# A change to a kernel

A Trainium2 kernel in raw Bass. Each change is traced through the code before it is run; then its result is given, and at the end why.

## The inputs

From the reference program:

~~~python
D_MODEL = 2048
BATCH = 1
SEQ = 256
DEPTH = 1
POOL_WINDOWS = (2, 4, 8, 16)
POOL_GROUPS = 4
POOL_GROUP_DIM = D_MODEL // 16
POOL_WIDTH = POOL_GROUPS * POOL_GROUP_DIM
GDN_HEAD_DIM = 128
GDN_HEADS = (3 * D_MODEL // 8) // GDN_HEAD_DIM
GDN_WIDTH = GDN_HEADS * GDN_HEAD_DIM
GDN_CONV = 4
GDN_CHUNK = 64
LRU_BLOCK_DIM = 128
LRU_WIDTH = D_MODEL - POOL_WIDTH - GDN_WIDTH
LRU_BLOCKS = LRU_WIDTH // LRU_BLOCK_DIM
LRU_CONV = 4
LRU_C = 8.0
IN_SIZES = (POOL_WIDTH, GDN_WIDTH, GDN_WIDTH, GDN_WIDTH, GDN_WIDTH, GDN_HEADS, GDN_HEADS, LRU_WIDTH, LRU_WIDTH)
IN_COLS = POOL_WIDTH + 4 * GDN_WIDTH + 2 * GDN_HEADS + 2 * LRU_WIDTH
D_FF = 3 * D_MODEL
FFN_CONV = 3
EPS = 1e-6
DEPTH_2 = 2
CHUNK = 64
Q_BLOCK = 128
N_BRANCH = 3
BRANCH_WIDTH = D_MODEL // 2
A_NOPE = 128
A_ROPE = 64
A_V = 128
A_HEADS = BRANCH_WIDTH // A_V
A_Q_RANK = D_MODEL // 4
A_KV_RANK = D_MODEL // 8
A_ROPE_THETA = 10000.0
B_DK = 64
B_DV = 128
B_HEADS = BRANCH_WIDTH // B_DV
B_ROT = B_DK // 4
def setup_inputs(seed=0):
    out = dict(first_inputs(seed))
    for name, value in second_inputs(seed + 1).items():
        if name != "x":
            out[name + "_2"] = value
    return out
def setup_inputs(seed=0):
    import zlib
    import numpy as np
    out = dict(_drawn_inputs(seed))
    spreads = {}
    factors = {'norm1_w': 3.225,
     'pool_b': 8.0,
     'gdn_norm_w': 5.776,
     'lru_conv_b': 2.809,
     'lru_ba': 8.0,
     'lru_bx': 8.0,
     'norm2_w': 3.378,
     'g_pre_2': 4.1,
     'a_g_cq_2': 8.0,
     'a_g_ckv_2': 8.0,
     'a_g_q_2': 8.0,
     'a_g_k_2': 8.0,
     'b_g_q_2': 8.0,
     'b_g_k_2': 8.0,
     'b_g_sub_2': 8.0,
     'c_g_q_2': 8.0,
     'c_g_k_2': 8.0,
     'c_rel_bias_2': 4.687}
    for name, (base, spread) in spreads.items():
        noise = np.random.default_rng([zlib.crc32(name.encode()), seed]).standard_normal(out[name].shape)
        drawn = base * np.exp(spread * noise) if base else spread * noise
        out[name] = jnp.asarray(drawn.astype(out[name].dtype))
    for name, factor in factors.items():
        out[name] = (out[name] * factor).astype(out[name].dtype)
    return out
~~~

## The kernel

This version passes the check below. Parts that the changes do not touch are left out, as marked.

~~~python
from contextlib import ExitStack
import concourse.bass as bass
import numpy as np
from concourse import mybir
F32 = mybir.dt.float32
F32R = mybir.dt.float32r
ALU = mybir.AluOpType
ACT = mybir.ActivationFunctionType
LN_EXP = "natural_log_exp_and_others"
GELU_TANH = "gelu_apprx_tanh_and_others"
SIGMOID = "sigmoid_and_others"
P = 128
# ... lines 13 to 17 left out
UNIT = KT * P
NEG = -1e30
POOL_WINDOWS = (2, 4, 8, 16)
GH = 6
# ... lines 22 to 80 left out
def build_program(nc, t, out):
    with ExitStack() as ctx:
        S = Semaphores(nc)
# ... lines 84 to 103 left out
        bank = [ctx.enter_context(nc.psum_tensor(f"bank{i}", [P, 512], F32)) for i in range(2)]
# ... lines 105 to 113 left out
        def split_hi(act, n, b, cols=UNIT):
            at_least(act, f"raw_full{b}", 16 * n + 16)
            at_least(act, "unit_done", 4 * n + b - 1)
            for c in parts(cols):
                act.activation(w_hi[:, b % 2, c], raw[:, b, c], ACT.Copy).then_inc(S["hi_done"], 1)
# ... lines 119 to 123 left out
        def split_lo_part(dve, n, b, k, cols=UNIT):
            c = parts(cols)[k]
            dve.wait_ge(S["hi_done"], 8 * n + 2 * b + k + 1)
            dve.tensor_tensor(w_lo[:, b % 2, c], raw[:, b, c], w_hi[:, b % 2, c].bitcast(F32),
                              ALU.subtract).then_inc(S["lo_done"], 1)
        def split_lo(dve, n, b, cols=UNIT):
            for k in range(2):
                split_lo_part(dve, n, b, k, cols)
# ... lines 132 to 207 left out
def first_block(nc, t, ctx, S, g):
    sb, at_least = g["sb"], g["at_least"]
    load_unit, split_hi, split_hi_part, split_lo, split_lo_part, unit, unit_tiles, of = (
        g[k] for k in ("load_unit", "split_hi", "split_hi_part", "split_lo", "split_lo_part", "unit", "unit_tiles", "of"))
    x, h, ident, ones, eps = (g[k] for k in ("x", "h", "ident", "ones", "eps"))
    bank, m, shared, mixed = g["bank"], g["m"], g["shared"], g["mixed"]
# ... lines 214 to 217 left out
    with ExitStack() as scope:
# ... lines 219 to 231 left out
        beta, gate_g, gcum, bexpg, egd = (buf(n, [2, GH]) for n in ("beta", "gate_g", "gcum", "bexpg", "egd"))
# ... lines 233 to 265 left out
        pd, py = sig, pre
# ... lines 267 to 329 left out
        def _(act):
# ... lines 331 to 333 left out
            for c in range(4):
# ... lines 335 to 337 left out
                if c == 0:
                    split_hi(act, 0, 0)
# ... lines 340 to 354 left out
            def take(i, b):
                act.wait_ge(S["u_done"], 4 * i + b + 1)
                at_least(act, ("k_normed", "k_normed", "kv_tr")[b], i)
                act.activation(pre[:, b, :], sig[:, b, :], ACT.Copy,
                               scale=vec("gdn_conv", i * 12 + 4 * b + 3)).then_inc(S["tap0"], 1)
# ... lines 360 to 366 left out
            def squares(i):
                act.wait_ge(S["silu"], 4 * i + 2)
                act.activation(sq[:, :, :], pre[:, 0:2, :], ACT.Square).then_inc(S["qk_sq"], 1)
            def head_side(i):
                def side(k):
                    if k == "split":
                        split_hi_part(act, i, 1, 0)
                    elif k == 0:
                        split_hi_part(act, i, 1, 1)
                        sigmoid(i - 1, 3)
                    elif k == 1:
                        take(i, 0)
                        split_hi(act, i, 2)
                        activate(i, 0)
                        take(i, 1)
                        split_hi(act, i, 3)
                    elif k == 2:
                        activate(i, 1)
                        take(i, 2)
                        split_hi(act, i + 1, 0)
                    elif k == 3:
                        squares(i)
                        activate(i, 2)
                    else:
                        take_z(i)
                return side
            def pool_side(k):
                if k == "split":
                    split_hi_part(act, B_POOL, 1, 0)
                elif k == 0:
                    split_hi_part(act, B_POOL, 1, 1)
                    sigmoid(GH - 1, 3)
                elif k == 1:
                    split_hi(act, B_POOL, 2)
                    split_hi(act, B_POOL, 3)
                elif k == 2:
                    split_hi(act, B_POOL + 1, 0)
            def norm_factor(j):
                act.wait_ge(S["qk_ss"], j + 1)
                act.activation(rs[:, :, :], m[0][:, :].rearrange("p (k s) -> p k s", k=2), ACT.Ln,
                               bias=eps[:, 0:1]).then_inc(S["qk_ln"], 1)
                act.wait_ge(S["qk_ln"], j + 1)
                act.activation(rs[:, :, :], rs[:, :, :], ACT.Exp, scale=-0.5).then_inc(S["qk_rs"], 1)
            def decay_rows(j):
                act.wait_ge(S["grow"], j + 1)
                act.activation(expg[:, :], m[2][:, 0:SEQ], ACT.Exp).then_inc(S["expg"], 1)
            def mix(j, side, more=True):
                side("split")
                act.wait_ge(S["dec"], 2 * j + 2)
                act.activation(dec[:, :], dec[:, :], ACT.Exp).then_inc(S["edec"], 1)
                side(0)
                act.wait_ge(S["kv_tr"], j + 1)
                for k, (src, col) in enumerate(((0, egd), (0, bexpg), (2, beta))):
                    for p in range(2):
                        act.activation(kcols[:, 2 * k + p, :], m[1][:, (src + p) * P:(src + p + 1) * P], ACT.Copy,
                                       scale=col[:, p, bass.ds(j, 1)]).then_inc(S["kcols"], 1)
                act.wait_ge(S["t1_tr"], j + 1)
                act.activation(tu[:, 0, :, :], m[4][:, 0:SEQ].rearrange("p (k s) -> p k s", k=2), ACT.Copy).then_inc(S["t1"], 1)
                side(1)
                act.wait_ge(S["wu"], j + 1)
                act.activation(wu[:, :, :, :], m[1][:, :].rearrange("p (a k s) -> p a k s", a=2, k=2), ACT.Copy).then_inc(S["wu_sb"], 1)
                side(2)
                act.wait_ge(S["o_done"], j + 1)
                act.activation(osq[:, :], m[3][:, 0:SEQ], ACT.Square).then_inc(S["osq"], 1)
                act.wait_ge(S["oss"], j + 1)
                act.activation(ors[:, :], m[4][:, 0:SEQ], ACT.Ln, bias=eps[:, 0:1], scale=1.0 / P).then_inc(S["oln"], 1)
                act.wait_ge(S["oln"], j + 1)
                act.activation(ors[:, :], ors[:, :], ACT.Exp, scale=-0.5).then_inc(S["ors"], 1)
                side(3)
                if more:
                    norm_factor(j + 1)
                act.wait_ge(S["oz"], j + 1)
                act.activation(mixed[:, bass.ds(MIX_GDN + j, 1), 0:SEQ], oy[:, :].unsqueeze(1), ACT.Copy).then_inc(S["mix_hi"], 1)
                if more:
                    decay_rows(j + 1)
                side(4)
            for b in range(3):
                if b < 2:
                    split_hi(act, 0, b + 1)
                if b == 0:
                    first_factor()
                take(0, b)
                activate(0, b)
                if b == 1:
                    split_hi(act, 0, 3)
                    act.wait_ge(S["sp_abs"], 1)
                    act.activation(sp_e[:, :], sp_t[:, :], ACT.Exp).then_inc(S["sp_e"], 1)
# ... lines 454 to 468 stand in the diff
            def gates(i):
                act.preload_act_table_set(LN_EXP)
                for s in range(2):
                    act.wait_ge(S["gate_mm"], 2 * i + s + 1)
                    for k in range(2):
                        act.activation(lg[:, s, k, :], m[s][:, k * SEQ:(k + 1) * SEQ], ACT.Exp, scale=-1.0,
                                       bias=neg_b[:, bass.ds(k * LB + 2 * i + s, 1)]).then_inc(S["lru_ge"], 1)
            def decays(i):
                lg_f = lg[:, :, :, :]
                act.wait_ge(S["lru_g1"], i + 1)
                act.activation(lg_f, lg_f, ACT.Ln).then_inc(S["lru_gln"], 1)
                act.wait_ge(S["lru_gln"], i + 1)
                act.activation(lg_f, lg_f, ACT.Exp, scale=-1.0).then_inc(S["lru_g"], 1)
                act.wait_ge(S["lru_y_log"], 2 * i + 2)
                act.activation(la[:, :, :], ly[:, :, :], ACT.Exp, scale=-1.0).then_inc(S["lru_a"], 1)
                act.preload_act_table_set(GELU_TANH)
                act.activation(lt[:, :, :], ly[:, :, :], ACT.Tanh, scale=0.5).then_inc(S["lru_t"], 1)
                act.wait_ge(S["gr"], 2 * i + 2)
                act.activation(gr[:, :, :], gr[:, :, :], ACT.Gelu_apprx_tanh).then_inc(S["gr_gelu"], 1)
                act.wait_ge(S["lru_t"], i + 1)
                act.activation(lt[:, :, :], lt[:, :, :], ACT.Sqrt).then_inc(S["lru_m"], 1)
            def recur(i):
                act.wait_ge(S["lru_y"], i + 1)
                act.activation(mixed[:, bass.ds(MIX_LRU + 2 * i, 2), 0:SEQ], lh[:, :, :], ACT.Copy).then_inc(S["mix_hi"], 1)
            def blocks(i, mix):
                n = B_LRU + i
                for s in range(2):
                    blk = 2 * i + s
                    split_hi(act, n, 2 * s + 1)
                    if s == 0:
                        if mix:
                            gates(i - 1)
                    act.wait_ge(S["lru_u"], blk + 1)
                    at_least(act, "lru_b", i - 1)
                    act.activation(conv_of[i][:, s, :], lru_in[s], ACT.Identity, bias=vec("lru_cb", blk),
                                   scale=vec("lru_conv", blk * 4 + 3)).then_inc(S["ltap0"], 1)
                    if s == 0:
                        split_hi(act, n, 2)
                        if mix:
                            decays(i - 1)
                            recur(i - 1)
                    if s == 1:
                        split_hi(act, n + 1, 0)
                    if not mix and s == 0:
                        for b in range(4):
                            act.wait_ge(S["pool_y"], b + 1)
                            act.activation(mixed[:, MIX_POOL + b, 0:SEQ], py[:, b, :], ACT.Copy).then_inc(S["mix_hi"], 1)
            act.wait_ge(S["pool_d"], 4)
            blocks(0, False)
            act.wait_ge(S["mix_lo"], GH + 4)
            for i in range(1, LB // 2):
                blocks(i, True)
            gates(LB // 2 - 1)
            decays(LB // 2 - 1)
            recur(LB // 2 - 1)
            act.preload_act_table_set(LN_EXP)
            def way_out(i):
                for b in range(4):
                    split_hi(act, B_WOUT + i + (b + 1) // 4, (b + 1) % 4)
                    act.wait_ge(S[f"x_add{b % 2}"], 2 * i + b // 2 + 1)
                    square_tile(act, 0, 4 * i + b, b)
                    gained_hi(act, 1, 4 * i + b, vec("norm2", 4 * i + b))
            way_out(0)
            with act.Fori(1, 4) as i:
                way_out(i)
            factor_act(act, 2, 0, rn[:, :])
            act.wait_ge(S["pre_gain"], 1)
            def ffn_third(third, last):
                n0 = B_FFN + third * FFN_BODIES
                with act.Fori(0, 8) as i:
                    n = n0 + i
                    for s in range(2):
                        pair = third * 16 + 2 * i + s
                        split_hi(act, n, 2 * s + 1)
                        act.wait_ge(S["ff_u"], pair + 1)
                        act.wait_ge(S[f"ff_prod{s}"], third * 8 + i)
                        act.activation(fg[:, s, :], pre[:, s, :], ACT.Copy,
                                       scale=vec("ffn_conv", 3 * pair + 2)).then_inc(S["ftap0"], 1)
                        act.wait_ge(S["fconv"], 2 * pair + 2)
                        act.activation(fg[:, s, :], fg[:, s, :], ACT.Gelu_apprx_tanh).then_inc(S["ff_gelu"], 1)
                        if s == 0:
                            split_hi(act, n, 2)
                        else:
                            split_hi(act, n + 1, 0)
# ... lines 553 to 556 left out
                with act.Fori(0, 4) as i:
                    n = n0 + 8 + i
                    for b in range(4):
                        split_hi(act, n + (b + 1) // 4, (b + 1) % 4)
# ... lines 561 to 569 left out
        def _(dve):
            dve.wait_ge(S["v1_in"], 16)
            for k in range(KT):
                gained_lo(dve, 0, k, vec("norm1", k))
                if k == 3:
                    split_lo(dve, 0, 0)
            dve.tensor_tensor(vec("pre0"), vec("pre0"), vec("final"), ALU.mult).then_inc(S["pre_gain"], 1)
            dve.tensor_scalar(neg_b[:, :], v1[:, V1["lru_ba"][0]:V1["lru_ba"][0] + 2 * LB], -1.0, None, ALU.mult).then_inc(S["neg_b"], 1)
            def take(i, b):
                dve.wait_ge(S["unit_done"], 4 * i + b + 1)
                if isinstance(i, int) and i == 0:
                    dve.wait_ge(S["norm_r"], 2)
                at_least(dve, "silu", 4 * i if b == 3 else 4 * i + b - 3)
                scaled(dve, pre[:, 3, :] if b == 3 else sig[:, b, :], bank[b % 2]).then_inc(S["u_done"], 1)
# ... lines 584 to 593 left out
            def gate_columns(j):
                at_least(dve, "grow", j)
                for p in range(2):
                    dve.tensor_scalar(gb[:, p, :], ones, gate_g[:, p, bass.ds(j, 1)], None, ALU.mult).then_inc(S["gb"], 1)
                    dve.tensor_scalar(gb[:, 2 + p, :], ones, beta[:, p, bass.ds(j, 1)], None, ALU.mult).then_inc(S["gb"], 1)
            def head_side(i):
                def side(k):
                    if k == 0:
                        one_plus(i - 1, 3)
                        split_lo_part(dve, i, 1, 0)
                    elif k == "split":
                        split_lo_part(dve, i, 1, 1)
                    elif k == 1:
                        take(i, 0)
                    elif k == 2:
                        tap(i, 0, 1)
                    elif k == 3:
                        tap(i, 0, 2)
                        split_lo_part(dve, i, 2, 0)
                    elif k == 4:
                        tap(i, 0, 3)
                        split_lo_part(dve, i, 2, 1)
                    elif k == 5:
                        take(i, 1)
# ... lines 618 to 620 left out
                    elif k == 7:
                        tap(i, 1, 2)
                        split_lo_part(dve, i, 3, 0)
                    elif k == 8:
                        tap(i, 1, 3)
                        split_lo_part(dve, i, 3, 1)
                    elif k == 9:
                        one_plus(i, 1)
                        gate_columns(i)
                        take(i, 2)
# ... lines 631 to 635 left out
                    elif k == 12:
                        split_lo(dve, i + 1, 0)
                    elif k == 13:
                        one_plus(i, 2)
                    elif k == 14:
                        take(i, 3)
# ... lines 642 to 661 left out
            def pool_side(k):
                if k == 0:
                    one_plus(GH - 1, 3)
                    split_lo_part(dve, B_POOL, 1, 0)
                elif k == "split":
                    split_lo_part(dve, B_POOL, 1, 1)
# ... lines 668 to 671 left out
                elif k in (3, 4):
                    split_lo_part(dve, B_POOL, 2, k - 3)
# ... lines 674 to 677 left out
                elif k in (7, 8):
                    split_lo_part(dve, B_POOL, 3, k - 7)
# ... lines 680 to 683 left out
                elif k == 12:
                    split_lo(dve, B_POOL + 1, 0)
# ... lines 686 to 690 left out
            def qk_normed(j):
                dve.wait_ge(S["qk_rs"], j + 1)
                dve.scalar_tensor_tensor(q_t[:, :], pre[:, 0, :], float(P) ** -0.5, rs[:, 0, :], ALU.mult, ALU.mult).then_inc(S["q_normed"], 1)
                dve.tensor_tensor(k_t[:, :], pre[:, 1, :], rs[:, 1, :], ALU.mult).then_inc(S["k_normed"], 1)
            def mix(j, side, more=True):
# ... lines 696 to 720 left out
                side("split")
                side(1)
                for lev in range(5):
                    k = 5 * j + lev
                    dve.wait_ge(S["lx"], k + 1)
                    dve.tensor_tensor(xm[:, :, :], m[0][:, 0:SEQ].rearrange("p (k s) -> p k s", k=2),
                                      level[1 + lev].unsqueeze(1).broadcast_to([P, 2, P]), ALU.mult).then_inc(S["xm"], 1)
                    side(2 + lev)
                    dve.wait_ge(S["ltu"], k + 1)
                    dve.tensor_tensor(tu[:, :, :, :].rearrange(flat), tu[:, :, :, :].rearrange(flat), m[4][:, :],
                                      ALU.subtract).then_inc(S["tu"], 1)
                side(7)
                dve.wait_ge(S["wu_sb"], j + 1)
                for n in range(4):
                    r = slice(64 * (n % 2), 64 * (n % 2) + 64)
                    if n == 0:
                        dve.tensor_copy(vn[r, 0, :], wu[r, 1, 0, :]).then_inc(S["vn"], 1)
                    else:
                        dve.wait_ge(S["ws"], 3 * j + n)
                        dve.tensor_tensor(vn[r, n % 2, :], wu[r, 1, n // 2, :], m[2][r, 0:P], ALU.subtract).then_inc(S["vn"], 1)
                    side(8 + n)
                    if n < 3:
                        dve.wait_ge(S["ds"], 3 * j + n + 1)
                        if n == 0:
                            dve.tensor_copy(state[:, :], m[5][:, 0:P]).then_inc(S["state"], 1)
                        else:
                            dve.scalar_tensor_tensor(state[:, :], state[:, :], expg[:, GC * n + GC - 1:GC * n + GC],
                                                     m[5][:, 0:P], ALU.mult, ALU.add).then_inc(S["state"], 1)
                side(12)
                dve.wait_ge(S["ors"], j + 1)
                at_least(dve, "mix_hi", j)
                dve.scalar_tensor_tensor(oy[:, :], m[3][:, 0:SEQ], vec("gdn_norm"), ors[:, :], ALU.mult,
                                         ALU.mult).then_inc(S["oy"], 1)
                side(13)
                if more:
                    qk_normed(j + 1)
                dve.wait_ge(S["mix_hi"], j + 1)
                dve.tensor_tensor(mixed[:, bass.ds(MIX_GDN + j, 1), SEQ:2 * SEQ], oy[:, :].unsqueeze(1),
                                  mixed[:, bass.ds(MIX_GDN + j, 1), 0:SEQ].bitcast(F32), ALU.subtract).then_inc(S["mix_lo"], 1)
                side(14)
            step = [0]
            def chain(ins):
                step[0] += 1
                ins.then_inc(S["gate_step"], 1)
                dve.wait_ge(S["gate_step"], step[0])
            def gate_logs():
                dve.wait_ge(S["ab_tok"], 1)
                chain(dve.tensor_copy(ab_sb[:, :, :].rearrange("p k c -> p (k c)"), m[1][:, 0:24]))
                chain(dve.tensor_tensor(sp_x[:, 0:12].rearrange("p (k c) -> p k c", k=2), ab_sb[:, :, 0:GH],
                                        vec("dt_bias").rearrange("p (k c) -> p k c", k=2), ALU.add))
                chain(dve.tensor_scalar(sp_x[:, 12:18], vec("lru_lam"), -1.0, None, ALU.mult))
                chain(dve.tensor_scalar(sp_r[:, :], sp_x[:, :], -1.0, None, ALU.mult))
                dve.tensor_tensor(sp_t[:, :], sp_x[:, :], sp_r[:, :], ALU.min).then_inc(S["sp_abs"], 1)
                dve.wait_ge(S["sp_e"], 1)
                chain(dve.tensor_scalar(sp_t[:, :], sp_e[:, :], 2.0, None, ALU.add))
                chain(dve.reciprocal(sp_r[:, :], sp_t[:, :]))
                chain(dve.tensor_tensor(sp_z[:, :], sp_e[:, :], sp_r[:, :], ALU.mult))
                chain(dve.tensor_tensor(sp_t[:, :], sp_z[:, :], sp_z[:, :], ALU.mult))
                chain(dve.tensor_scalar(sp_r[:, :], sp_t[:, :], 1.0 / 19, None, ALU.mult))
                for k in (17, 15, 13, 11, 9, 7, 5, 3):
                    chain(dve.scalar_tensor_tensor(sp_r[:, :], sp_r[:, :], 1.0 / k, sp_t[:, :], ALU.add, ALU.mult))
                chain(dve.scalar_tensor_tensor(sp_r[:, :], sp_r[:, :], 1.0, sp_z[:, :], ALU.add, ALU.mult))
                chain(dve.tensor_scalar(sp_r[:, :], sp_r[:, :], 2.0, None, ALU.mult))
                chain(dve.scalar_tensor_tensor(sp[:, :], sp_x[:, :], 0.0, sp_r[:, :], ALU.max, ALU.add))
                chain(dve.tensor_scalar(sp[:, 12:18], sp[:, 12:18], LRU_C, None, ALU.mult))
                dve.wait_ge(S["a_exp"], 1)
                flat = gate_g[:, :, :].rearrange("p k c -> p (k c)")
                dve.scalar_tensor_tensor(flat, sp[:, 0:12], -1.0, na[:, :], ALU.mult, ALU.mult).then_inc(S["gate_g"], 1)
            for b in range(3):
                if b < 2:
                    split_lo(dve, 0, b + 1)
                if b == 0:
                    dve.wait_ge(S["ab_hi"], 1)
                    dve.tensor_tensor(ab_lo[:, :], w_ab, ab_hi[:, :].bitcast(F32), ALU.subtract).then_inc(S["ab_lo"], 1)
                take(0, b)
                for d in (1, 2, 3):
                    tap(0, b, d)
                one_plus(0, b)
                if b == 1:
                    dve.wait_ge(S["ab_mm"], 1)
# ... lines 801 to 814 stand in the diff
                              gcum[:, :, :].rearrange("p k c -> p (k c)"), ALU.subtract).then_inc(S["gd"], 1)
            dve.wait_ge(S["exp_gc"], 1)
            bex = bexpg[:, :, :].rearrange("p k c -> p (k c)")
            dve.tensor_tensor(bex, bex, bflat, ALU.mult).then_inc(S["bexpg"], 1)
# ... lines 819 to 826 stand in the diff
            def pooled():
                for b in range(4):
                    dve.wait_ge(S["pool_mm"], b + 1)
                    dve.tensor_scalar(py[:, b, :], m[b % 2][:, 0:SEQ], vec("pool_b", b), vec("pool_scale", b), ALU.add,
                                      ALU.mult).then_inc(S["pool_y"], 1)
                    dve.wait_ge(S["mix_hi"], GH + b + 1)
                    dve.tensor_tensor(mixed[:, MIX_POOL + b, SEQ:2 * SEQ], py[:, b, :], mixed[:, MIX_POOL + b, 0:SEQ].bitcast(F32),
                                      ALU.subtract).then_inc(S["mix_lo"], 1)
            def gates(i):
                dve.wait_ge(S["lru_ge"], 4 * i + 4)
                lg_f = lg[:, :, :, :].rearrange("p a k s -> p (a k s)")
                dve.tensor_scalar(lg_f, lg_f, 1e18, 1.0, ALU.min, ALU.add).then_inc(S["lru_g1"], 1)
            def decays(i):
                dve.wait_ge(S["lru_g"], i + 1)
                for s in range(2):
                    dve.tensor_scalar(ly[:, s, :], lg[:, s, 0, :], sp[:, bass.ds(12 + 2 * i + s, 1)], None, ALU.mult).then_inc(S["lru_y_log"], 1)
            def inputs(i):
                dve.wait_ge(S["lru_m"], i + 1)
                fl = "p k s -> p (k s)"
                dve.scalar_tensor_tensor(lt[:, :, :].rearrange(fl), la[:, :, :].rearrange(fl), 1.0, lt[:, :, :].rearrange(fl),
                                         ALU.add, ALU.mult).then_inc(S["lru_m2"], 1)
                dve.wait_ge(S["lru_m2"], i + 1)
                dve.memset(lt[:, :, 0:1], 1.0).then_inc(S["lru_m0"], 1)
                dve.wait_ge(S["lru_m0"], i + 1)
                dve.tensor_tensor(lg[:, :, 1, :], lg[:, :, 1, :], lt[:, :, :], ALU.mult).then_inc(S["lru_bi"], 1)
            def recur(i):
                dve.wait_ge(S["lru_b"], i + 1)
                at_least(dve, "mix_hi", GH + 4 + i)
                for s in range(2):
                    dve.tensor_tensor_scan(lh[:, s, :], la[:, s, :], lg[:, s, 1, :], 0.0, ALU.mult, ALU.add).then_inc(S["lru_h"], 1)
                dve.wait_ge(S["lru_h"], 2 * i + 2)
                dve.wait_ge(S["gr_gelu"], i + 1)
                dve.tensor_tensor(lh[:, :, :], lh[:, :, :], gr[:, :, :], ALU.mult).then_inc(S["lru_y"], 1)
                dve.wait_ge(S["mix_hi"], GH + 4 + i + 1)
                two = bass.ds(MIX_LRU + 2 * i, 2)
                dve.tensor_tensor(mixed[:, two, SEQ:2 * SEQ], lh[:, :, :], mixed[:, two, 0:SEQ].bitcast(F32),
                                  ALU.subtract).then_inc(S["mix_lo"], 1)
            def blocks(i, mix):
                n = B_LRU + i
                for s in range(2):
                    blk = 2 * i + s
                    split_lo(dve, n, 2 * s + 1)
                    if s == 0:
                        if mix:
                            gates(i - 1)
                    dve.wait_ge(S["unit_done"], 4 * n + 2 * s + 1)
                    at_least(dve, "lconv", 3 * blk - 3)
                    scaled(dve, lru_in[s], bank[0]).then_inc(S["lru_u"], 1)
                    dve.wait_ge(S["ltap0"], blk + 1)
                    for d in (1, 2, 3):
                        if d > 1:
                            dve.wait_ge(S["lconv"], 3 * blk + d - 1)
                        dve.scalar_tensor_tensor(conv_of[i][:, s, d:], lru_in[s][:, 0:SEQ - d], vec("lru_conv", blk * 4 + 3 - d),
                                                 conv_of[i][:, s, d:], ALU.mult, ALU.add).then_inc(S["lconv"], 1)
                    if s == 0:
                        split_lo(dve, n, 2)
                    if mix and s == 0:
                        decays(i - 1)
                        inputs(i - 1)
                        recur(i - 1)
                    if not mix and s == 0:
                        pooled()
                    dve.wait_ge(S["unit_done"], 4 * n + 2 * s + 2)
                    at_least(dve, "lru_y", i)
                    scaled(dve, gr[:, s, :], bank[1]).then_inc(S["gr"], 1)
                    if s == 1:
                        split_lo(dve, n + 1, 0)
            blocks(0, False)
            for i in range(1, LB // 2):
                blocks(i, True)
            gates(LB // 2 - 1)
            decays(LB // 2 - 1)
            inputs(LB // 2 - 1)
            recur(LB // 2 - 1)
            with dve.Fori(B_WOUT, B_FFN) as n:
                for b in range(4):
                    split_lo(dve, n + (b + 1) // 4, (b + 1) % 4)
                    dve.wait_ge(S["unit_done"], 4 * n + b + 1)
                    ft = bass.ds(4 * n + (b - 4 * B_WOUT), 1)
                    dve.tensor_tensor(x[:, ft, :], x[:, ft, :], bank[b % 2][:, 0:SEQ].unsqueeze(1), ALU.add).then_inc(S[f"x_add{b % 2}"], 1)
                    dve.wait_ge(S[f"x_add{b % 2}"], 2 * (n - B_WOUT) + b // 2 + 1)
                    gained_lo(dve, 1, 4 * n + (b - 4 * B_WOUT), vec("norm2", 4 * n + (b - 4 * B_WOUT)))
            dve.wait_ge(S["norm_r"], 4)
            def ffn_third(third, last):
                n0 = B_FFN + third * FFN_BODIES
                with dve.Fori(0, 8) as i:
                    n = n0 + i
                    for s in range(2):
                        pair = third * 16 + 2 * i + s
                        split_lo(dve, n, 2 * s + 1)
                        dve.wait_ge(S["unit_done"], 4 * n + 2 * s + 1)
                        dve.wait_ge(S["fconv"], 2 * pair)
                        scaled(dve, pre[:, s, :], bank[0]).then_inc(S["ff_u"], 1)
                        dve.wait_ge(S["ftap0"], pair + 1)
                        for d in (1, 2):
                            if d > 1:
                                dve.wait_ge(S["fconv"], 2 * pair + d - 1)
                            dve.scalar_tensor_tensor(fg[:, s, d:], pre[:, s, 0:SEQ - d], vec("ffn_conv", 3 * pair + 2 - d),
                                                     fg[:, s, d:], ALU.mult, ALU.add).then_inc(S["fconv"], 1)
                        if s == 0:
                            split_lo(dve, n, 2)
                        else:
                            split_lo(dve, n + 1, 0)
                        dve.wait_ge(S["unit_done"], 4 * n + 2 * s + 2)
                        dve.wait_ge(S[f"ff_prod{s}"], third * 8 + i)
                        scaled(dve, pre[:, 2 + s, :], bank[1]).then_inc(S["ff_v"], 1)
                        dve.wait_ge(S["ff_v"], pair + 1)
                        dve.wait_ge(S["ff_gelu"], pair + 1)
                        dve.wait_ge(S[f"ff_hi{s}"], third * 8 + i)
                        dve.tensor_tensor(fp[:, s, :], fg[:, s, :], pre[:, 2 + s, :], ALU.mult).then_inc(S[f"ff_prod{s}"], 1)
                        dve.wait_ge(S[f"ff_hi{s}"], third * 8 + i + 1)
                        ft = bass.ds(2 * i + s, 1)
                        dve.tensor_tensor(mixed[:, ft, SEQ:2 * SEQ], fp[:, s, :].unsqueeze(1), mixed[:, ft, 0:SEQ].bitcast(F32),
                                          ALU.subtract).then_inc(S["ff_lo"], 1)
                with dve.Fori(0, 4) as i:
                    n = n0 + 8 + i
                    for b in range(4):
                        split_lo(dve, n + (b + 1) // 4, (b + 1) % 4)
                        dve.wait_ge(S["unit_done"], 4 * n + b + 1)
                        ft = bass.ds(4 * i + b, 1)
                        dve.tensor_tensor(x[:, ft, :], x[:, ft, :], bank[b % 2][:, 0:SEQ].unsqueeze(1), ALU.add).then_inc(S[f"x_add{b % 2}"], 1)
                        if last:
                            dve.wait_ge(S[f"x_add{b % 2}"], (third + 1) * (KT // 2) + 2 * i + b // 2 + 1)
                            gained_lo(dve, 2, 4 * i + b, vec("pre0", 4 * i + b))
            with dve.Fori(0, THIRDS - 1) as third:
                ffn_third(third, False)
            ffn_third(THIRDS - 1, True)
        @block.tensor
        def _(pe):
            def tr(out_, in_):
                return pe.transpose(out_, in_, ident)
            def free(i, b):
                at_least(pe, "u_done", 4 * i + b - 1)
            def free_pool(i, b):
                if b < 2:
                    free(i, b)
                else:
                    pe.wait_ge(S["pool_u"], b - 1)
            def filler(n, free, first=0):
                at = [8 * first]
                def fill(pieces):
                    for _ in range(pieces):
                        b, k = at[0] // 8, at[0] % 8
                        if k == 0:
                            free(n, b)
                        unit_tiles(pe, n, b, of(h), bank[b % 2][:, 0:SEQ], 2 * k, 2 * k + 2)
                        at[0] += 1
                return fill
            def mix(j, fill):
                pe.wait_ge(S["qk_sq"], j + 1)
                at_least(pe, "xm", 5 * j)
                pe.matmul(m[0][:, :], ones, sq[:, :, :].rearrange("p k s -> p (k s)"), start=True, stop=True).then_inc(S["qk_ss"], 1)
                fill(2)
                pe.wait_ge(S["gb"], 4 * j + 4)
                at_least(pe, "vn", 4 * j)
                for p in range(2):
                    pe.matmul(m[2][:, p * P:(p + 1) * P], gb[:, p, :], upto, start=True, stop=True)
                for p in range(2):
                    mm = pe.matmul(m[2][:, SEQ + p * P:SEQ + (p + 1) * P], gb[:, 2 + p, :], ident, start=True, stop=True)
                mm.then_inc(S["grow"], 1)
# ... lines 987 to 992 stand in the diff
                for p in range(2):
                    mm = tr(m[1][:, (2 + p) * P:(3 + p) * P], pre[:, 2, p * P:(p + 1) * P])
                mm.then_inc(S["kv_tr"], 1)
                at_least(pe, "oy", j)
                for p in range(2):
                    c = slice(p * P, (p + 1) * P)
                    pe.matmul(m[3][:, c], k_t[:, c], k_t[:, c], start=True, stop=True)
                for p in range(2):
                    c = slice(p * P, (p + 1) * P)
                    mm = pe.matmul(m[3][:, SEQ + p * P:SEQ + (p + 1) * P], k_t[:, c], q_t[:, c], start=True, stop=True)
                mm.then_inc(S["kkq"], 1)
                fill(5)
                pe.wait_ge(S["u1"], j + 1)
                at_least(pe, "oln", j)
                for p in range(2):
                    mm = tr(m[4][:, p * P:(p + 1) * P], tu[:, 1, p, :])
                mm.then_inc(S["t1_tr"], 1)
                fill(1)
                pe.wait_ge(S["t1"], j + 1)
                for lev in range(5):
                    k = 5 * j + lev
                    at_least(pe, "tu", k)
                    for p in range(2):
                        mm = pe.matmul(m[0][:, p * P:(p + 1) * P], aa[:, 0, p, :], tu[:, 0, p, :], start=True, stop=True)
                    mm.then_inc(S["lx"], 1)
                    fill(1)
                    pe.wait_ge(S["xm"], k + 1)
                    for p in range(2):
                        pe.matmul(m[4][:, p * P:(p + 1) * P], tu[:, 1, p, :], xm[:, p, :], start=True, stop=True)
                    for p in range(2):
                        mm = pe.matmul(m[4][:, SEQ + p * P:SEQ + (p + 1) * P], xm[:, p, :], tu[:, 1, p, :], start=True, stop=True)
                    mm.then_inc(S["ltu"], 1)
                    fill(1)
                pe.wait_ge(S["tu"], 5 * j + 5)
                pe.wait_ge(S["kcols"], 6 * j + 6)
                for p in range(2):
                    pe.matmul(m[1][:, p * P:(p + 1) * P], kcols[:, 2 + p, :], tu[:, 1, p, :], start=True, stop=True)
                for p in range(2):
                    mm = pe.matmul(m[1][:, SEQ + p * P:SEQ + (p + 1) * P], tu[:, 1, p, :], kcols[:, 4 + p, :], start=True, stop=True)
                mm.then_inc(S["wu"], 1)
                fill(2)
                pe.wait_ge(S["wu_sb"], j + 1)
                pe.wait_ge(S["qdec"], j + 1)
                pe.wait_ge(S["vn_zero"], 1)
                for n in range(4):
                    p, hf = n // 2, n % 2
                    c = slice(GC * n, GC * n + GC)
                    if n:
                        pe.wait_ge(S["state"], 3 * j + n)
                        pe.matmul(m[2][:, 0:P], wu[:, 0, p, :], state[:, :], start=True, stop=True).then_inc(S["ws"], 1)
                        pe.matmul(m[3][:, c], state[:, :], qdec[:, c], start=True, stop=False)
                        fill(1)
                    pe.wait_ge(S["vn"], 4 * j + n + 1)
                    mm = pe.matmul(m[3][:, c], vn[:, hf, :], aa[:, 1, p, GC * hf:GC * hf + GC], start=n == 0, stop=True)
                    if n < 3:
                        pe.matmul(m[5][:, 0:P], kcols[:, p, :], vn[:, hf, :], start=True, stop=True).then_inc(S["ds"], 1)
                        fill(1)
                mm.then_inc(S["o_done"], 1)
                fill(2)
                pe.wait_ge(S["osq"], j + 1)
                pe.matmul(m[4][:, 0:SEQ], ones, osq[:, :], start=True, stop=True).then_inc(S["oss"], 1)
                fill(2)
            unit(pe, 0, 0, of(h), [(bank[0][:, 0:SEQ], 0, KT, True, True)], normed(pe, 0))
            pe.wait_ge(S["const_in"], 16)
            pe.wait_ge(S["norm_add"], 8)
            for e in range(2):
                last = pe.matmul(m[0][:, 0:SEQ], ones, tn[:, 0, e * SEQ:(e + 1) * SEQ], start=e == 0, stop=e == 1)
            last.then_inc(S["norm_mm"], 1)
            fill = filler(0, free, 1)
            fill(8)
            pe.wait_ge(S["ab_lo"], 1)
            for k in range(KT):
                c = slice(2 * GH * k, 2 * GH * k + P)
                a_hi, a_lo = of(h)(k)
                pe.matmul(m[1][:, 0:SEQ], ab_hi[:, c], a_hi, start=k == 0, stop=False)
                pe.matmul(m[1][:, 0:SEQ], ab_hi[:, c], a_lo, start=False, stop=False)
                last = pe.matmul(m[1][:, 0:SEQ], ab_lo[:, c], a_hi, start=False, stop=k == KT - 1)
            last.then_inc(S["ab_mm"], 1)
            fill(4)
# ... lines 1072 to 1078 left out
            pe.wait_ge(S["gate_g"], 1)
            flat = gate_g[:, :, :].rearrange("p k c -> p (k c)")
# ... lines 1081 to 1202 left out
def hybrid_layers(nc, t, out, ctx, S, g):
    sb, at_least = g["sb"], g["at_least"]
    load_unit, split_hi, split_lo, unit, of = (g[k] for k in ("load_unit", "split_hi", "split_lo", "unit", "of"))
    x, h, ident, ones, ones64, eps = (g[k] for k in ("x", "h", "ident", "ones", "ones64", "eps"))
    bank, m, sqx, tn, rn, mid = (g[k] for k in ("bank", "m", "sqx", "tn", "rn", "mixed"))
# ... lines 1208 to 1210 left out
    with ExitStack() as scope:
# ... lines 1212 to 1385 left out
        def _(act):
# ... lines 1387 to 1401 left out
            def squares(T, k, src):
                act.wait_ge(S["h_ss"], T)
                act.activation(sq[:, k, :], src, ACT.Square).then_inc(S["h_sq"], 1)
# ... lines 1405 to 1440 left out
            def pair_hooks(l, j, k):
                T, pair = head_no(l, BR_A, 2 * j), l * (NH // 2) + j
                if k == 0:
# ... lines 1444 to 1446 left out
                    squares(T + 1, 0, pre[:, 1, :])
                    squares(T + 1, 1, pre[:, 4, :])
# ... lines 1449 to 1481 left out
            def pair_body(l, i, hooks):
                n, pair = base(l) + L_A + i, l * (NH // 2) + i
                T = head_no(l, BR_A, 2 * i)
                for b in range(4):
                    split_hi(act, n + (b + 1) // 4, (b + 1) % 4, {1: UQ, 2: HALF}.get(b, UNIT))
# ... lines 1487 to 1498 left out
                    if b == 2:
# ... lines 1500 to 1502 left out
                        squares(T, 0, bank[0][:, 0:SEQ])
                        act.activation(pre[:, 0:2, :], bank[0][:, :].rearrange("p (k s) -> p k s", k=2), ACT.Copy).then_inc(S["bank0"], 1)
                    else:
                        squares(T, 1, bank[1][:, 0:SEQ])
# ... lines 1507 to 1509 left out
            def head_body(l, br, i, hooks):
                n, T = base(l) + (L_B, L_C)[br - 1] + i, head_no(l, br, i)
                for b in range(4):
                    split_hi(act, n + (b + 1) // 4, (b + 1) % 4)
                    hooks(b)
                    if b < 2:
                        act.wait_ge(S[f"bank{b}"], 2 * (n - N_FIRST) + 1)
                        squares(T, b, pre[:, 3 * b, :])
# ... lines 1518 to 1527 left out
            def comb_body(l, br, i, hooks, split_y=False):
                n = base(l) + L_COMB[br] + i
                for b in range(4):
                    split_hi(act, n + (b + 1) // 4, (b + 1) % 4, (HALF, UNIT)[b % 2])
# ... lines 1532 to 1544 left out
            for l in range(NL):
                n0 = base(l)
                for b in range(8):
                    cols = {5: HALF, 6: HALF}.get(b, UNIT)
                    split_hi(act, n0 + (b + 1) // 4, (b + 1) % 4, cols)
# ... lines 1550 to 1574 left out
                with act.Fori(0, 4) as i:
                    for b in range(4):
                        split_hi(act, n0 + L_OUT + i + (b + 1) // 4, (b + 1) % 4)
# ... lines 1578 to 1584 left out
        def _(dve):
# ... lines 1586 to 1709 left out
            def pair_body(l, i, hooks):
                n, pair = base(l) + L_A + i, l * (NH // 2) + i
                for b in range(4):
                    split_lo(dve, n + (b + 1) // 4, (b + 1) % 4, {1: UQ, 2: HALF}.get(b, UNIT))
# ... lines 1714 to 1723 left out
            def head_body(l, br, i, hooks):
                n, T = base(l) + (L_B, L_C)[br - 1] + i, head_no(l, br, i)
                for b in range(4):
                    split_lo(dve, n + (b + 1) // 4, (b + 1) % 4)
# ... lines 1728 to 1736 left out
            def comb_body(l, br, i, hooks, split_y=False):
                n = base(l) + L_COMB[br] + i
                for b in range(4):
                    split_lo(dve, n + (b + 1) // 4, (b + 1) % 4, (HALF, UNIT)[b % 2])
# ... lines 1741 to 1764 left out
            for l in range(NL):
# ... lines 1766 to 1780 left out
                for b in range(8):
                    n = n0 + b // 4
                    split_lo(dve, n0 + (b + 1) // 4, (b + 1) % 4, {5: HALF, 6: HALF}.get(b, UNIT))
# ... lines 1784 to 1822 left out
                with dve.Fori(0, 4) as i:
                    n = n0 + L_OUT + i
                    for b in range(4):
                        split_lo(dve, n + (b + 1) // 4, (b + 1) % 4)
# ... lines 1827 to 2093 left out
~~~

## The check

Each version is built for the chip and then run in the instruction-level simulator with its race detector on. The run must end, and the outputs must be finite and agree with the reference within bounds. A version can fail by a data race, a semaphore race, a deadlock, NaN or inf, wrong values, a read of memory that it has not written, or a refusal by the build. The simulator fills memory that was never written with NaN and refuses most reads of bytes that still belong to an earlier tile.

## Change 1, to the kernel above

~~~diff
--- before.py
+++ after.py
@@ -454,15 +454,15 @@
                     act.activation(beta[:, :, :], ab_sb[:, :, GH:2 * GH],
                                    ACT.Exp, scale=-1.0).then_inc(S["beta_e"], 1)
                     act.activation(na[:, :], vec("a_log"), ACT.Exp).then_inc(S["a_exp"], 1)
-            split_hi(act, 1, 0)
-            squares(0)
+                    squares(0)
+                    split_hi(act, 1, 0)
+            norm_factor(0)
+            decay_rows(0)
             take_z(0)
             act.wait_ge(S["sums_sb"], 1)
             act.activation(bexpg[:, :, :], sums[:, 0:12].rearrange("p (k c) -> p k c", k=2), ACT.Exp).then_inc(S["exp_gc"], 1)
             act.wait_ge(S["gd"], 1)
             act.activation(egd[:, :, :], egd[:, :, :], ACT.Exp).then_inc(S["egd"], 1)
-            norm_factor(0)
-            decay_rows(0)
             with act.Fori(1, GH) as i:
                 mix(i - 1, head_side(i))
             mix(GH - 1, pool_side, False)
@@ -801,14 +801,18 @@
                     dve.tensor_tensor(oy[0:2 * GH, :], m[1][0:2 * GH, 0:SEQ], rn[0:2 * GH, :], ALU.mult).then_inc(S["ab_rows"], 1)
                     split_lo(dve, 0, 3)
                     gate_logs()
-            split_lo(dve, 1, 0)
-            take(0, 3)
+            split_lo_part(dve, 1, 0, 0)
             dve.wait_ge(S["beta_e"], 1)
             bflat = beta[:, :, :].rearrange("p k c -> p (k c)")
             chain(dve.tensor_scalar(bflat, bflat, 1.0, None, ALU.add))
             chain(dve.reciprocal(bflat, bflat))
+            dve.wait_ge(S["gate_g"], 1)
+            gate_columns(0)
+            split_lo_part(dve, 1, 0, 1)
+            take(0, 3)
             dve.wait_ge(S["gate_sums"], 1)
             dve.tensor_copy(sums[:, :], m[1][:, 32:60]).then_inc(S["sums_sb"], 1)
+            qk_normed(0)
             dve.wait_ge(S["sums_sb"], 1)
             chain(dve.tensor_copy(gcum[:, :, :].rearrange("p k c -> p (k c)"), sums[:, 0:12]))
             dve.tensor_tensor(egd[:, :, :].rearrange("p k c -> p (k c)"), sums[:, 16:28],
@@ -819,8 +823,6 @@
             dve.wait_ge(S["masks_in"], 16)
             dve.wait_ge(S["bexpg"], 1)
             dve.wait_ge(S["egd"], 1)
-            gate_columns(0)
-            qk_normed(0)
             with dve.Fori(1, GH) as i:
                 mix(i - 1, head_side(i))
             mix(GH - 1, pool_side, False)
@@ -987,6 +989,7 @@
                 fill(2)
                 pe.wait_ge(S["k_normed"], j + 1)
                 pe.wait_ge(S["silu"], 4 * j + 3)
+                pe.wait_ge(S["sums_sb"], 1)
                 at_least(pe, "wu_sb", j)
                 for p in range(2):
                     tr(m[1][:, p * P:(p + 1) * P], k_t[:, p * P:(p + 1) * P])
~~~

### Trace

1. The diff, hunk by hunk.
 - ACT: `squares(0)` and `split_hi(act, 1, 0)` move into the `if b == 1:` body (sq, w_hi slot 0; qk_sq, hi_done). `norm_factor(0)` and `decay_rows(0)` move ahead of `take_z(0)` (m[0], rs, m[2], expg; qk_ln, qk_rs, expg).
 - DVE: `split_lo(dve, 1, 0)` is cut in two. `gate_columns(0)` goes between the halves behind a new `gate_g` wait (gb). `qk_normed(0)` goes after the sums copy (q_t, k_t).
 - DVE: the old calls behind the masks_in, bexpg and egd waits disappear.
 - PE: `mix` gains a wait on sums_sb before the transposes into m[1].

2. ACT, b = 1. Does `squares(0)` have its input? It waits silu >= 2; `activate(0, 0)` and `activate(0, 1)` precede it, so the count can be reached without `activate(0, 2)`.

3. Can `split_hi(act, 1, 0)` block there? It waits raw_full0 >= 32 and unit_done >= 4*1+0-1 = 3, so unit (0,2) must finish while ACT has not yet run `take(0, 2)`. PE's `free(0, 2)` needs u_done >= 1. Weights for (0,2) were split at the top of b = 1. If the left-out PE lines place the end of that unit after the gate_g wait, gate_g comes from `gate_logs`, which needs sp_e and a_exp; ACT issues both before `squares(0)`. DVE reaches `gate_logs` before `take(0, 2)`. No cycle shows. hi_done order stays (0,2), (0,3), (1,0), so its values remain 5-6, 7-8, 9-10.

4. ACT now meets `norm_factor(0)` before `take_z(0)`. It needs qk_ss >= 1, the first matmul of PE's `mix(0)`, for which qk_sq is 1. Unit 0 before that needs `free(0, 3)`, u_done >= 2, which DVE's takes supply. Next, `decay_rows(0)` needs grow >= 1, hence gb >= 4 and two filler pieces of unit (1,0). Those need hi_done 9 (already issued), the first lo half, and u_done >= 3.

5. DVE side of that chain: part 0 waits hi_done 9; beta_e comes from ACT in b = 1; gate_g is its own; `gate_columns(0)` raises gb to 4; part 1 waits hi_done 10; `take(0, 3)` waits unit_done 4 with silu >= 0; gate_sums follows from gate_g; then `qk_normed(0)` waits qk_rs 1 from ACT. ACT gives qk_rs before it waits for grow. Nothing here waits for `take_z(0)` or for ACT's sums_sb wait, so ACT proceeds afterwards with u_done 4 and sums_sb 1. A deadlock would need a hidden wait; none is printed.

6. Operands of `gate_columns(0)`: beta passes through two `chain` waits, and gate_g has its own wait, as the Trainium skill's vector page demands for same-engine read-after-write. Does `ones` lose cover with masks_in removed ahead of it? PE waits const_in 16 before the norm matmul, and `take(0, 0)` waits norm_r 2, which depends on that matmul. It stays ordered.

7. m[1]: DVE reads `m[1][:, 32:60]` while `mix(0)` may now be running. The transposes write `m[1]`. The skill's PSUM page makes overlapping engine access to one bank and quadrant an error. `pe.wait_ge(S["sums_sb"], 1)` orders the read first; k_normed, issued later on DVE, is not the only guard. For j = 1 to 5 that wait is already met. m[0] holds qk_ss until ACT's Ln; the next write to m[0] comes after later waits.

8. The heaviest suspicion: `qk_normed(0)` used to follow the bexpg product and the egd wait, so kv_tr implied both. Now kv_tr can come first. ACT's kcols read `egd`, `bexpg` and `beta` after kv_tr. Is bexpg unordered? ACT's `mix` first waits `S["dec"], 2 * j + 2`, that is 2, and then edec follows. DVE's dec writers are in its `mix`, past `dve.wait_ge(S["bexpg"], 1)` and `dve.wait_ge(S["egd"], 1)`. dec 2 therefore carries both, ACT's own egd write included.

9. qk_normed's inputs: rs through qk_rs; pre[:, 0:2] through silu, squares, qk_sq, qk_ss, qk_rs. gcum and egd still read sums after the sums_sb wait. For j = GH-1, `more` is False and nothing moved. Aliases of sq, gb or k_t in left-out lines cannot be judged.

10. Weighed: the riskiest new access is ACT's kcols read of bexpg, closed by the dec wait; next is the m[1] overwrite, closed by sums_sb. No cycle was found. The forecast is that the version passes, with hidden buffer sharing as the remaining doubt.

Verdict before the run: it passes the check (chance of passing: 82 in 100).

### Result

The version passed the check. It also gave the right result on a Trainium2 chip.

## Why change 1 passed

A near version failed with a data race:

~~~text
PsumBankConflict: PSUM bank conflict (core 0): PE WRITE(m1) and the earlier DVE READ(m1) both use PSUM bank 3, partitions 0-31, and nothing orders them: the earlier instruction is DVE instruction #78 and engine PE is only synchronized with DVE instructions through #77.
Prior Instruction I-1537 : DVE TensorCopy wait:S[gate_sums]>=1 out=[dt.float32@sums_set:[[28, 128], [1, 28]]] in=[dt.float32@m1_set+32:[[512, 128], [1, 28]]]  update:S[sums_sb]++1
[cut]
~~~

From that version to this one:

~~~diff
--- before.py
+++ after.py
@@ -811,7 +811,7 @@
             split_lo_part(dve, 1, 0, 1)
             take(0, 3)
-            qk_normed(0)
             dve.wait_ge(S["gate_sums"], 1)
             dve.tensor_copy(sums[:, :], m[1][:, 32:60]).then_inc(S["sums_sb"], 1)
+            qk_normed(0)
             dve.wait_ge(S["sums_sb"], 1)
             chain(dve.tensor_copy(gcum[:, :, :].rearrange("p k c -> p (k c)"), sums[:, 0:12]))
@@ -990,4 +990,5 @@
                 pe.wait_ge(S["k_normed"], j + 1)
                 pe.wait_ge(S["silu"], 4 * j + 3)
+                pe.wait_ge(S["sums_sb"], 1)
                 at_least(pe, "wu_sb", j)
                 for p in range(2):
~~~

The easiest place to break was `m[1]`. It holds the gate sums that DVE copies with `dve.tensor_copy(sums[:, :], m[1][:, 32:60])`, and PE's `mix(0)` transposes `k_t` into it. Before the change `qk_normed(0)` stood after `dve.wait_ge(S["sums_sb"], 1)`, so PE's `k_normed` wait came after the copy. The change moves `qk_normed(0)` earlier, so that order has to be kept.

The near version called `qk_normed(0)` ahead of the copy and had no PE wait on `sums_sb`. PE's `k_normed` wait then covered DVE only through #77, likely the `k_normed` multiply, while the copy is #78. The message names the PE write and the DVE read of m1 in PSUM bank 3.

Here the call follows the copy, and `pe.wait_ge(S["sums_sb"], 1)` waits on the copy's own increment before the `tr` into `m[1]`. That wait alone orders the pair. Since the message counts DVE in order, the new place of the call would likely satisfy the checker too; each edit alone is not run.

The rule comes from the message, and the Trainium skill's PSUM page agrees: two engines may not touch one bank and quadrant at once, and the hardware does not stall.

The trace in hindsight. Step 7 decided it: the `m[1]` overwrite is ordered by the `sums_sb` wait. Step 10 ranked the `kcols` read of `bexpg` as riskier than `m[1]`; the near run shows that `m[1]` was the place that broke. Step 8 rested on left-out lines for where `dec` is written, step 6 on left-out lines for what raises `norm_r`, and steps 3 to 5 on unseen PE waits. The pass and the chip result settle the deadlock doubt and the hidden sharing doubt of step 9 for this build.

To carry over. When a producer call is moved earlier on its engine, list the reads that its semaphore used to cover for another engine, here the copy out of `m[1]`, and find a wait on each that still comes before the overwrite.
